# A change to a kernel

A Trainium2 kernel in raw Bass. Each change is traced through the code before it is run; then its result is given, and at the end why.

## The inputs

From the reference program:

~~~python
D_MODEL = 1024
BATCH = 1
SEQ = 256
DEPTH = 2
HEAD_DIM = 64
BLOCK = 128
ROPE_THETA = 10000.0
EPS = 1e-6
A_HEADS = 8
IDX_HEADS = 4
IDX_DIM = 64
TOPK_MAX = 256
B_Q_HEADS = 8
B_KV_HEADS = 2
WINDOW = 128
C_HEADS = 8
A_WIDTH = A_HEADS * HEAD_DIM
B_WIDTH = B_Q_HEADS * HEAD_DIM
B_KV_WIDTH = B_KV_HEADS * HEAD_DIM
C_WIDTH = C_HEADS * HEAD_DIM
SPLIT_SIZES = (
    A_WIDTH, A_WIDTH, A_WIDTH, A_WIDTH,
    IDX_HEADS * IDX_DIM, IDX_DIM, IDX_HEADS,
    B_WIDTH, B_KV_WIDTH, B_KV_WIDTH, B_WIDTH,
    C_WIDTH, C_WIDTH, C_WIDTH, C_WIDTH,
    D_MODEL, D_MODEL, D_MODEL,
)
D_IN = int(sum(SPLIT_SIZES))
SPLIT_OFFSETS = [int(o) for o in np.cumsum(SPLIT_SIZES)[:-1]]
CTX_LEN = 256
GRID_W = 64
N_MIXERS = 4
GROUP_W = D_MODEL // N_MIXERS
D_MIX = GROUP_W * N_MIXERS
HG_DK = 64
HG_DV = 64
HG_HEADS = GROUP_W // HG_DV
HG_CHUNK = 64
GA_HEADS = GROUP_W // HEAD_DIM
GA_KV = GA_HEADS // 2
DF_V = 64
DF_QK = DF_V // 2
DF_HEADS = GROUP_W // DF_V
WN_KV = WN_HEADS // 2
def setup_inputs(seed=0):
    out = dict(first_inputs(seed))
    for name, value in second_inputs(seed + 1).items():
        if name != "x":
            out[name + "_2"] = value
    return out
def setup_inputs(seed=0):
    import zlib
    import numpy as np
    out = dict(_drawn_inputs(seed))
    spreads = {}
    factors = {'norm_g': 8.0,
     'b_ada': 7.13,
     'sinks': 8.0,
     'w_br_a': 3.265,
     'w_br_b': 3.764,
     'final_g': 2.832,
     'ctx_2': 4.631,
     'b_ada_2': 8.0,
     'hg_lb_logits_2': 8.0,
     'hg_norm_g_2': 45.002,
     'ga_q_norm_g_2': 8.0,
     'ga_k_norm_g_2': 22.012,
     'df_lambda_2': 8.0,
     'df_subln_g_2': 64.0,
     'wn_sink_2': 64.0}
    for name, (base, spread) in spreads.items():
        noise = np.random.default_rng([zlib.crc32(name.encode()), seed]).standard_normal(out[name].shape)
        drawn = base * np.exp(spread * noise) if base else spread * noise
        out[name] = __import__('jax').numpy.asarray(drawn.astype(out[name].dtype))
    for name, factor in factors.items():
        out[name] = (out[name] * factor).astype(out[name].dtype)
    return out
~~~

## The kernel

This version passes the check below. Parts that the changes do not touch are left out, as marked.

~~~python
from contextlib import ExitStack
import numpy as np
import concourse.bass as bass
from concourse import mybir
F32 = mybir.dt.float32
U32 = mybir.dt.uint32
ALU = mybir.AluOpType
ACT = mybir.ActivationFunctionType
AX = mybir.AxisListType
P = 128
D = 1024
T = 256
KB = D // P
HD = 64
DEPTH = 2
TOPK = T // 4
# ... lines 17 to 23 stand in the diff
W_SCALE = 4 ** -0.5 * 64 ** -0.5
ALPHA = (2.0 * DEPTH) ** 0.25
LAM_INIT = [0.8 - 0.6 * float(np.exp(-0.3 * l)) for l in range(DEPTH)]
# ... lines 27 to 36 left out
    def __init__(self, kind, qt, maps, keys, seq=0):
        self.kind, self.qt, self.maps, self.keys, self.seq = kind, qt, maps, keys, seq
# ... lines 39 to 45 left out
    for kind in ("G", "N"):
# ... lines 47 to 57 left out
def has_unit(item):
    return item[0] in UNIT_KINDS and not (item[0] == "out" and item[2] == (1,))
def weave(jobs, fill):
# ... lines 61 to 64 left out
    for n in range(jobs + 2):
# ... lines 66 to 69 left out
        if n >= 2:
            s.append(("mix", n - 2))
        if 1 <= n <= jobs:
            s.append(("turn", n - 1))
            more()
# ... lines 75 to 86 stand in the diff
    s = [("start",)]
    s += [proj("iq"), proj("ik"), ("rot", "iq", 0), proj("bv"), ("rot", "ik", 0), proj("bq", 0),
          ("dots", 0), proj("bq", 1), ("rot", "bq", 0), ("dots", 1), proj("cq", 0), ("rot", "bq", 1),
          proj("cq", 1), proj("ck", 0)]
    fill = [[proj("ck", 1)], [proj("cv", 0)], [proj("cv", 1)],
            [proj("aq", 0)], [proj("aq", 1), ("rot", "aq", 0)], [proj("ak", 0), ("rot", "aq", 1)],
            [proj("ak", 1), ("rot", "ak", 0)], [proj("av", 0), ("rot", "ak", 1)], [proj("av", 1)]]
    fill += [[proj("gate", i)] for i in range(6)] + [[proj("m", i)] for i in range(4)]
    s += weave(len(JOBS_ONE), fill) + [i for f in fill for i in f]
    s += [("gates",), ("sig", 0)]
# ... lines 97 to 104 stand in the diff
    start = [proj("ff", 0, (1, 0) if ctx_out else both), proj("fb"), proj("hq", 0, own), proj("hi"),
             proj("kk"), ("sq", "bk"), proj("vv"), ("rot", "nk", 0), ("norm", "bk"), proj("bq", 0, own), ("sq", "bq"),
             ("decay",), ("rot", "bk", 0), proj("fv"), ("norm", "bq")]
# ... lines 108 to 128 left out
    jobs = weave(len(jobs_two(ctx_out)), fill)
    s = start + jobs + [i for f in fill for i in f]
    if ctx_out:
        at = max(s.index(("mix", last_differential(jobs_two(True), 0))), s.index(("gate", 0, 0))) + 1
        s[at + 4:at + 4] = [("gate", 0, 1)]
        s[at + 3:at + 3] = [("norm", "f0")]
        s[at:at] = [("sq", "f0")]
# ... lines 136 to 156 stand in the diff
        self.name, self.script, self.reps, self.layer, self.jobs = name, script, reps, layer, jobs
        kinds = [i[0] for i in script]
        n = {}
        events = sum(self.events(i) for i in script)
        units = sum(map(has_unit, script))
        for b in range(BANKS):
            n[f"full{b}"] = n[f"drained{b}"] = len(range(b, events, BANKS))
        for s in range(RING):
            n[f"landed{s}"] = 16 * len(range(s, units, RING))
        for q in ("logits_ready", "exps_done", "probs_ready", "turned", "turns_copied", "mixed", "y_copied"):
            n[q] = len(jobs)
        n["maxed"] = softmaxes(jobs, len(jobs))
        n["rope_done"] = kinds.count("rot")
        n["soft_ready"] = n["sticks_done"] = n["clamped"] = sum(j.kind == "C" for j in jobs)
# ... lines 171 to 177 stand in the diff
        n["dots_ready"] = n["relu_done"] = n["picked"] = kinds.count("dots")
        n["gates_done"], n["y_ready"] = (1, 3) if one else (0, kinds.count("gate"))
        n["sig_done"] = kinds.count("sig")
# ... lines 181 to 189 left out
    def events(self, item):
        kind = item[0]
        if kind == "proj":
# ... lines 193 to 198 stand in the diff
            Section("finale", FINALE), Section("two0", script_two(True), 1, 0, jobs_two(True)),
            Section("two1", script_two(False), 1, 1, jobs_two(False))]
# ... lines 201 to 207 stand in the diff
        self.base = dict(STARTS)
        self.links = 0
    def at(self, name, k):
        count = self.base.get(name, 0) + self.L * self.sec.per.get(name, 0) + k
        assert not isinstance(count, int) or count > 0, (name, k)
        return count
    def fills(self, e):
        return self.at(f"full{e % BANKS}", e // BANKS + 1)
    def linked(self):
        self.n += 1
        return self.links + self.L * self.per_pass + self.n
    def items(self):
        e = u = 0
        self.first, self.unit = {}, {}
# ... lines 222 to 229 stand in the diff
    def run(self, body):
        for sec in SECTIONS:
            self.sec, self.n, self.L = sec, 0, 0
            self.per_pass = LOOP_LINKS.get(self.chain, 0)
# ... lines 234 to 248 left out
        at = f % (2 * q)
# ... lines 250 to 266 left out
def constants():
    eye = np.eye(P, dtype=np.float32)
    i, j = np.indices((P, P))
    common = [eye, np.ones((P, P)), (i // HD == j // HD) * 1.0, -np.ones((P, P)), np.where(i >= j, -1.0, 0.0)]
# ... lines 271 to 274 left out
    one = [rope_matrix(HD, False), np.cos(ang), np.sin(ang), *causal, *[c + np.float32(NEG) for c in causal], swa[1]]
    two = [rope_matrix(HD, True), rope_matrix(HD // 2, True)]
# ... lines 277 to 284 left out
ONE_B, ONE_G, ONE_SINK, ONE_COND, ONE_W = 0, 24, 32, 40, 40 + KB * CONDS
TWO_B, TWO_G, TWO_BETA, TWO_LB, TWO_HN, TWO_QN, TWO_KN, TWO_SUB, TWO_SINK, TWO_LAM, TWO_W = (
    0, 24, 32, 40, 44, 45, 46, 47, 48, 52, 180)
class Memory:
    def __init__(self, sb, psum):
        self.ring = sb("ring", [P, RING, KB * 256])
        self.x = sb("x", [P, 2, KB, T])
        self.u = sb("u", [P, 2, KB, T])
        self.S = sb("S", [P, 2, 1024])
        self.PT = sb("PT", [P, 2, 1024])
        self.raw = sb("raw", [P, 2, 512])
        self.turned = sb("turned", [P, 2, 512])
        self.rs = sb("rs", [P, 512])
# ... lines 298 to 304 stand in the diff
        self.eps = sb("eps", [P, 2])
        self.stat = sb("stat", [P, 2, 5, 8])
        self.small = sb("small", [P, 64])
# ... lines 308 to 314 stand in the diff
        def cut(sizes):
            at, out = 0, {}
            for q, n in sizes:
                out[q] = region[:, at:at + n]
# ... lines 319 to 321 left out
        blocks = lambda a: a.rearrange("p (b t) -> p b t", t=T)
# ... lines 323 to 325 left out
        self.one = {q: blocks(a) if q in ("aq", "ak", "iq", "ik", "bq", "cq", "ck", "gate", "m", "y", "product") else a
                    for q, a in r.items()}
        self.one["av"] = r["av"].rearrange("p (t n) -> p t n", t=2)
# ... lines 329 to 345 stand in the diff
        self.two["fv"] = r["fv"].rearrange("p (k n) -> p k n", n=256)
        self.two["bv"] = r["bv"].rearrange("p (k n) -> p k n", n=128)
        self.two["nv"] = r["nv"].rearrange("p (k n) -> p k n", n=128)
        self.two["bk"] = r["bk"].rearrange("p (s t) -> p s t", s=2)
# ... lines 350 to 357 left out
                   "cos32": t[:, 768:1024], "sin32": t[:, 1024:1280], "window": [t[:, 1280:1792], t[:, 1792:2304]]}
        self.levels = {m: t[:, 2304 + i * P:2304 + (i + 1) * P].bitcast(U32) for i, m in enumerate(LEVELS[1:-1])}
        self.bank = [psum(f"event{b}", [P, 512]) for b in range(BANKS)]
# ... lines 361 to 369 stand in the diff
    return [i[1:] for i in sec.script if i[0] == "rot"]
def value_of(mem, one, job, m, kt):
    b, part = job.maps[m]
# ... lines 373 to 383 left out
def alternate(job):
# ... lines 385 to 387 left out
    half = len(order) // 2
    return [p for pair in zip(order[:half], order[half:]) for p in pair]
def shares_values(job):
    return job.kind in ("B", "G", "N")
def job_blocks(job):
    return [(m * job.keys + kt * P) for m, _, _ in heads_of(job) for kt in range(job.keys // P)]
def program(nc, dram):
    with ExitStack() as ctx:
        mem = Memory(lambda n, s: ctx.enter_context(nc.sbuf_tensor(n, s, F32)),
# ... lines 397 to 403 stand in the diff
        def _(eng):
            stream(eng, sems, mem, dram)
        @block.tensor
# ... lines 407 to 409 left out
        def _(eng):
            scalar(eng, sems, mem, dram)
# ... lines 412 to 417 left out
def bank_semaphores(sems):
    return [sems[f"full{b}"] for b in range(BANKS)], [sems[f"drained{b}"] for b in range(BANKS)]
# ... lines 420 to 422 left out
    return sum(s.reps * unit_count(s) for s in SECTIONS[:SECTIONS.index(sec)])
ROWS = sum(s.reps * unit_count(s) for s in SECTIONS)
def latest(*events):
# ... lines 426 to 432 stand in the diff
    for u in range(RING):
        eng.dma_start(mem.ring[:, u, :], dram["w"][u]).then_inc(sems[f"landed{u}"], 16)
    def body(w, sec):
        units = [(item, e, n) for n, (item, e) in enumerate((i, e) for i, e, u in w.items() if has_unit(i))]
        row = first_row(sec) + w.L * len(units)
        if sec.name == "prologue":
            eng.dma_start(mem.x[:, 0, :, :], dram["x"]).then_inc(sems["x0_in"], 16)
        if sec.name == "finale":
            eng.wait_ge(sems["squares_ready"], w.at("squares_ready", 0))
            eng.dma_start(mem.tables[:, 0:3200], dram["two"]).then_inc(sems["tables_in"], 16)
        for item, e, u in units:
# ... lines 444 to 454 stand in the diff
                eng.wait_ge(full[last % BANKS], w.fills(last))
            slot = u % RING
            eng.dma_start(mem.ring[:, slot, :], dram["w"][row + n]).then_inc(sems[f"landed{slot}"], 16)
        if sec.name == "one":
            eng.wait_ge(sems["squares_ready"], w.at("squares_ready", 4))
            eng.dma_start(mem.par[:, :], dram["par"][w.L + 1]).then_inc(sems["params_in"], 16)
        if sec.name == "prologue":
            eng.dma_start(mem.tables[:, 0:1664], dram["one"]).then_inc(sems["tables_in"], 16)
            eng.dma_start(mem.fin_g[:, :], dram["final_g"]).then_inc(sems["rest_in"], 16)
            eng.dma_start(mem.x[:, 1, :, :], dram["ctx"]).then_inc(sems["rest_in"], 16)
            eng.dma_start(mem.par2[:, :, :], dram["par2"]).then_inc(sems["rest_in"], 16)
    w.run(body)
    eng.wait_ge(sems["x_normed"], w.at("x_normed", 0))
    eng.dma_start(dram["out"], mem.x[:, 0, :, :]).then_inc(sems["stored"], 16)
    eng.wait_ge(sems["stored"], 16)
def tensor(eng, sems, mem):
    full, drained = bank_semaphores(sems)
    mine = sems["pe_links"]
    mm = eng.matmul
    c = mem.common
    def body(w, sec):
        one = sec.name == "one"
# ... lines 477 to 482 left out
        for item, e, u in w.items():
            kind = item[0]
            if kind in UNIT_KINDS and kind != "mv":
# ... lines 486 to 514 stand in the diff
                bank = mem.bank[e % BANKS]
                for k in range(KB):
                    if k % 2 == 0:
                        eng.wait_ge(sems["squares_ready"], w.at("squares_ready", k // 2 + 1))
                    ins = mm(bank[:, 0:T], c["ones"], mem.u[:, 0, k, :], start=k == 0, stop=k == KB - 1)
                ins.then_inc(full[e % BANKS], 1)
            elif kind == "proj":
                _, name, i, seqs = item
                for n, q in enumerate(seqs):
                    if not one and q not in seen:
                        eng.wait_ge(sems["u_ready"], w.at("u_ready", 1 - q if sec.name == "two0" else q - 1))
# ... lines 526 to 541 left out
                    ins.then_inc(full[(e + n) % BANKS], 1)
            elif kind == "rot":
# ... lines 544 to 555 left out
                for ev in latest(e - BANKS, *raw_events):
                    eng.wait_ge(drained[ev % BANKS], w.fills(ev))
                mm(mem.bank[e % BANKS][:, 0:width], R, mem.raw[:, r % 2, 0:width], start=True, stop=True).then_inc(full[e % BANKS], 1)
# ... lines 559 to 618 left out
            elif kind == "turn":
                n, job = item[1], sec.jobs[item[1]]
                eng.wait_ge(sems["probs_ready"], w.at("probs_ready", n + 1))
                S = mem.S[:, n % 2, :]
# ... lines 623 to 636 left out
            elif kind == "mix":
# ... lines 638 to 645 left out
                elif n == 0 or job.kind == "F" and sec.jobs[n - 1].kind != "F":
                    ev = w.first[("proj", "vv" if n == 0 else "fv", 0, (0, 1))]
# ... lines 648 to 670 left out
            elif kind == "merge":
                _, br, half = item
# ... lines 673 to 709 left out
            elif kind == "level":
# ... lines 711 to 713 left out
                if m == 0:
                    ev = w.first[next(i for i in sec.script if i[:2] == ("proj", "hq"))] + q
                    eng.wait_ge(drained[ev % BANKS], w.fills(ev))
                ops = buf["ops"][:, p % 2]
# ... lines 718 to 739 left out
            elif kind == "state":
                ev = w.first[("khatT",)] + 1
# ... lines 742 to 753 left out
            elif kind == "hout":
                q = item[1]
                if q == 0:
                    p = preps.index((0, "qc"))
                    eng.wait_ge(sems["ops_ready"], w.at("ops_ready", p + 1))
                    ev = w.first[("state",)]
                    eng.wait_ge(drained[ev % BANKS], w.fills(ev))
# ... lines 761 to 773 left out
                for b, to, at in spots if q == 0 else []:
                    for d in range(2):
                        for s in range(2):
                            part = slice(HD * s, HD * s + HD)
                            ins = mm(bank[part, at], buf["state"][part, d, b, :],
                                     buf["ops"][part, p % 2, d, b, to * P:(to + 1) * P], start=False, stop=d == 1,
                                     skip_group_check=True)
                ins.then_inc(full[e % BANKS], 1)
            elif kind in ("mean", "var"):
                q = item[1]
                if kind == "mean":
                    ev = w.first[("out", 3, (q,))]
                    eng.wait_ge(drained[ev % BANKS], w.fills(ev))
# ... lines 787 to 793 left out
                ins.then_inc(full[e % BANKS], 1)
    eng.wait_ge(sems["consts_in"], 16)
    Walk(eng, "pe_links").run(body)
def scalar(eng, sems, mem, dram):
    full, drained = bank_semaphores(sems)
    mine = sems["act_links"]
    act = eng.activation
    def body(w, sec):
        one = sec.name == "one"
# ... lines 803 to 807 left out
        if sec.name == "two0":
            eng.wait_ge(sems["small_a"], 2)
            act(mem.small[:, 8:16], mem.small[:, 0:8], ACT.Exp)
            act(mem.small[:, 20:24], mem.small[:, 16:20], ACT.Exp).then_inc(sems["small_b"], 1)
        for item, e, u in w.items():
            kind = item[0]
            if kind == "stats":
                eng.wait_ge(full[e % BANKS], w.fills(e))
# ... lines 816 to 818 left out
                eng.wait_ge(sems["rs_ready"], w.at("rs_ready", 1))
            elif kind == "start":
                for k in range(KB):
# ... lines 822 to 831 stand in the diff
                if name in ("av", "bv", "cv", "hi", "fv", "vv"):
                    continue
                for n, q in enumerate(seqs):
                    ev = e + n
                    eng.wait_ge(full[ev % BANKS], w.fills(ev))
# ... lines 837 to 846 left out
                    if one:
                        if (name, i) in ropes:
                            act(raw, bank[:, :], func, scale=scale).then_inc(drained[ev % BANKS], 1)
                            eng.wait_ge(drained[ev % BANKS], w.fills(ev))
                        else:
                            dst = buf[name][:, 2 * i:2 * i + 2, :]
                            act(dst, split2(bank), func, scale=scale).then_inc(drained[ev % BANKS], 1)
                            eng.wait_ge(drained[ev % BANKS], w.fills(ev))
                    elif name == "kk":
# ... lines 856 to 858 left out
                        act(raw_n[:, 0:256] if q == 0 else buf["nk"][:, 1, :], bank[:, 256:512], func)\
                            .then_inc(drained[ev % BANKS], 1)
                        eng.wait_ge(drained[ev % BANKS], w.fills(ev))
                    elif (name, i) in ropes and q == 0:
                        act(raw, bank[:, :], func, scale=scale).then_inc(drained[ev % BANKS], 1)
                        eng.wait_ge(drained[ev % BANKS], w.fills(ev))
                    else:
# ... lines 866 to 870 left out
                        act(dst, split2(bank), func, scale=scale).then_inc(drained[ev % BANKS], 1)
                        eng.wait_ge(drained[ev % BANKS], w.fills(ev))
# ... lines 873 to 879 left out
            elif kind == "logits":
                n, job = item[1], sec.jobs[item[1]]
                eng.wait_ge(sems["turned"], w.at("turned", n - 1))
                S = mem.S[:, n % 2, :]
# ... lines 884 to 892 left out
                else:
                    eng.wait_ge(sems["maxed"], w.at("maxed", softmaxes(sec.jobs, n + 1)))
# ... lines 895 to 916 left out
            elif kind == "gates":
                g = buf["gate"][:, :, :]
                act(g, g, ACT.Silu).then_inc(sems["gates_done"], 1)
# ... lines 920 to 929 left out
            elif kind == "sq":
                eng.wait_ge(sems["normed"], w.at("normed", sqs.index(item[1])))
                if item[1] in ("f0", "f1"):
                    eng.wait_ge(sems["y_copied"], w.at("y_copied", last_differential(sec.jobs, int(item[1][1])) + 1))
                act(split2(mem.rs), norm_source(mem, item[1], ropes), ACT.Square).then_inc(sems["sq_done"], 1)
                eng.wait_ge(sems["sq_done"], w.at("sq_done", sqs.index(item[1]) + 1))
            elif kind == "norm":
                eng.wait_ge(full[e % BANKS], w.fills(e))
# ... lines 938 to 947 left out
            elif kind == "prep" and item[2] != 0:
                p = preps.index(item[1:])
                eng.wait_ge(sems["gaps_ready"], w.at("gaps_ready", p + 1))
                act(buf["gaps"], buf["gaps"], ACT.Exp).then_inc(sems["decays_ready"], 1)
                eng.wait_ge(sems["decays_ready"], w.at("decays_ready", p + 1))
            elif kind == "khatT":
                for d in range(2):
                    eng.wait_ge(full[(e + d) % BANKS], w.fills(e + d))
# ... lines 956 to 958 left out
            elif kind == "hout":
                eng.wait_ge(full[e % BANKS], w.fills(e))
# ... lines 961 to 966 left out
            elif kind == "var":
                q = item[1]
                eng.wait_ge(full[e % BANKS], w.fills(e))
# ... lines 970 to 974 left out
                for k in range(KB):
                    beta = mem.par2[:, sec.layer, TWO_BETA + k:TWO_BETA + k + 1]
                    ins = act(mem.x[:, q, k, :], mem.x[:, q, k, :], ACT.Identity, bias=beta)
                ins.then_inc(sems["x_normed"], 1)
# ... lines 979 to 985 stand in the diff
            .then_inc(sems["squares_ready"], 1)
    Walk(eng, "act_links").run(body)
# ... lines 988 to 992 left out
    return job.kind in ("B", "N")
# ... lines 994 to 1013 left out
def vector(eng, sems, mem):
    full, drained = bank_semaphores(sems)
    mine = sems["dve_links"]
    tt, ts, stt = eng.tensor_tensor, eng.tensor_scalar, eng.scalar_tensor_tensor
    def small_parameters(w):
        s, par = mem.small, mem.par2
# ... lines 1020 to 1034 left out
        eng.memset(s[:, 60:61], 0.0).then_inc(sems["small_a"], 1)
        eng.wait_ge(sems["small_b"], 1)
        e0, e1 = s[:, 8:12], s[:, 12:16]
        tt(s[:, 48:52], e0, e1, ALU.add).then_inc(mine, 1)
# ... lines 1039 to 1047 left out
        tt(s[:, 48:52], s[:, 8:12], s[:, 12:16], ALU.add).then_inc(mine, 1)
# ... lines 1049 to 1051 left out
        ts(s[:, OML:OML + 8], s[:, LB:LB + 8], -1.0, 1.0, ALU.mult, ALU.add).then_inc(mine, 1)
        eng.wait_ge(mine, w.linked())
        for l in range(DEPTH):
            stt(out=s[:, NLAM + l:NLAM + l + 1], in0=s[:, 21 + 2 * l:22 + 2 * l], scalar=-LAM_INIT[l],
                in1=s[:, 20 + 2 * l:21 + 2 * l], op0=ALU.add, op1=ALU.subtract).then_inc(mine, 1)
            eng.wait_ge(mine, w.linked())
            ts(s[:, QN8 + l:QN8 + l + 1], par[:, l, TWO_QN:TWO_QN + 1], HD ** -0.5, None, ALU.mult).then_inc(mine, 1)
            eng.wait_ge(mine, w.linked())
            ts(s[:, SUBG + l:SUBG + l + 1], par[:, l, TWO_SUB:TWO_SUB + 1], 1.0 - LAM_INIT[l], None, ALU.mult).then_inc(mine, 1)
            eng.wait_ge(mine, w.linked())
    def body(w, sec):
        one, l = sec.name == "one", sec.layer
# ... lines 1064 to 1070 left out
        if one:
            eng.wait_ge(sems["params_in"], w.at("params_in", 0))
            tt(mem.mod[:, :, 0], mem.mod_next[:, :, 0], mem.par[:, ONE_B:ONE_B + 24], ALU.add).then_inc(mine, 1)
            eng.wait_ge(mine, w.linked())
            stt(out=mem.gs[:, :], in0=mem.mod[:, KB:2 * KB, 0], scalar=1.0, in1=mem.par[:, ONE_G:ONE_G + KB],
                op0=ALU.add, op1=ALU.mult).then_inc(mine, 1)
            eng.wait_ge(mine, w.linked())
# ... lines 1078 to 1120 stand in the diff
                    stt(out=mem.u[:, 0, k, :], in0=mem.x[:, 0, k, :], scalar=mem.gs[:, k:k + 1],
                        in1=mem.rs[:, 0:T], op0=ALU.mult, op1=ALU.mult).then_inc(sems["u_scaled"], 1)
                    eng.wait_ge(sems["u_scaled"], w.at("u_scaled", k + 1))
# ... lines 1124 to 1130 left out
            elif kind == "proj" and item[1] in (("av", "bv", "cv") if one else ("hi", "fv", "vv")):
                _, name, i, seqs = item
                for n, q in enumerate(seqs):
                    eng.wait_ge(full[(e + n) % BANKS], w.fills(e + n))
# ... lines 1135 to 1146 left out
            elif kind == "rot":
# ... lines 1148 to 1152 left out
                eng.wait_ge(full[e % BANKS], w.fills(e))
                sine = mem.t1["sin"] if one else mem.t2["sin32" if name in ("fq", "fk") else "sin64"]
                dst = mem.turned[:, r % 2, 0:width].rearrange("p (b t) -> p b t", t=T)
                tt(dst, bank[:, 0:width].rearrange("p (b t) -> p b t", t=T), wide(sine, width // T), ALU.mult).then_inc(drained[e % BANKS], 1)
# ... lines 1157 to 1159 left out
            elif kind == "logits":
# ... lines 1161 to 1166 left out
                if mask is None:
                    eng.tensor_reduce(stat[:, 0, 0:nm], mem.LG[:, 0:nm * K].rearrange("p (m k) -> p m k", m=nm),
                                      AX.X, ALU.max).then_inc(mine, 1)
                    eng.wait_ge(mine, w.linked())
                else:
                    for m in range(nm):
# ... lines 1173 to 1175 left out
                        eng.tensor_tensor_reduce(out=logits, in0=logits, in1=mask, scale=1.0, scalar=TAKEN,
                                                 op0=ALU.add, op1=ALU.max, accum_out=stat[:, 0, m:m + 1]).then_inc(mine, 1)
# ... lines 1178 to 1190 left out
            elif kind == "soft":
                n, job = item[1], sec.jobs[item[1]]
                nm, K, stat = len(job.maps), job.keys, mem.stat[:, n % 2]
                S = mem.S[:, n % 2, :]
# ... lines 1195 to 1206 left out
                if job.kind == "F":
# ... lines 1208 to 1210 left out
                    for m in range(0, nm, 2):
                        first = S[:, m * K:(m + 1) * K]
# ... lines 1213 to 1252 left out
            elif kind == "gate":
                q, part = item[1:]
                y, g = buf["y"][:, q], buf["g"][:, q]
                if part == 0:
                    for i in range(4):
                        own = next(j for j in sec.script if j[:3] == ("proj", "g", i))
                        ev = w.first[own] + own[3].index(q)
# ... lines 1260 to 1289 left out
            elif kind == "merge":
                _, br, half = item
# ... lines 1292 to 1310 left out
            elif kind == "out":
                _, i, seqs = item
                for n, q in enumerate(seqs):
                    eng.wait_ge(full[(e + n) % BANKS], w.fills(e + n))
                    for j in range(2):
                        b = 2 * i + j
                        cond = 0 if one else q
# ... lines 1318 to 1332 left out
            elif kind == "decay":
                for q in ("ff", "fb"):
                    ev = w.first[next(i for i in sec.script if i[:2] == ("proj", q))]
# ... lines 1336 to 1363 left out
            elif kind == "prep":
                _, s, m = item
                p = preps.index((s, m))
                ops, gaps = buf["ops"][:, p % 2], buf["gaps"]
# ... lines 1368 to 1372 left out
                ev = w.first[next(i for i in sec.script if i[:2] == ("proj", "hq"))] + (s if m != "khat" else 0)
# ... lines 1374 to 1387 left out
            elif kind == "level":
                _, q, m = item
                for t in range(2):
                    eng.wait_ge(full[(e + t) % BANKS], w.fills(e + t))
# ... lines 1392 to 1401 left out
            elif kind == "state":
                eng.wait_ge(full[e % BANKS], w.fills(e))
                eng.tensor_copy(buf["state"].rearrange("p d b n -> p (d b n)"), bank[:, 0:256]).then_inc(drained[e % BANKS], 1)
                eng.wait_ge(drained[e % BANKS], w.fills(e))
            elif kind == "mean":
                q = item[1]
                eng.wait_ge(full[e % BANKS], w.fills(e))
                mean = mem.turned[:, q, 0:T]
                ts(mean, bank[:, 0:T], 1.0 / D, None, ALU.mult).then_inc(drained[e % BANKS], 1)
                eng.wait_ge(drained[e % BANKS], w.fills(e))
                tt(mem.x[:, q], mem.x[:, q], wide(mean, KB), ALU.subtract).then_inc(sems["centred"], 1)
# ... lines 1413 to 1422 left out
    def pick_keys(w, qt):
# ... lines 1424 to 1426 left out
        ts(mem.small[:, 0:4], o["bv"][:, qt, P:P + 4], W_SCALE, None, ALU.mult).then_inc(mine, 1)
        eng.wait_ge(mine, w.linked())
        for h in range(4):
            at = 512 * (h % 2) + h // 2 * K
            stt(out=score, in0=mem.PT[:, qt, at:at + K], scalar=mem.small[:, h:h + 1],
                in1=score if h else mem.t1["causal"][qt], op0=ALU.mult, op1=ALU.add).then_inc(mine, 1)
# ... lines 1433 to 1439 left out
            eng.wait_ge(mine, w.linked())
        tt(work, work, score, ALU.not_equal).then_inc(mine, 1)
        eng.wait_ge(mine, w.linked())
# ... lines 1443 to 1448 stand in the diff
    Walk(eng, "dve_links").run(body)
def pool(eng, sems, mem):
    full, drained = bank_semaphores(sems)
    mine = sems["pool_links"]
    tt = eng.tensor_tensor
    def strict(t):
        v = t[:, 0:1024].rearrange("p (s n) -> p s n", s=4)[:, :, 0:P]
        return eng.affine_select(out=v, in_=v, compare_op=ALU.is_gt, fill=0.0, base=0, pattern=[[0, 4], [1, P]],
                                 channel_multiplier=-1)
    def body(w, sec):
        one = sec.name == "one"
# ... lines 1460 to 1464 left out
        for item, e, u in w.items():
            kind = item[0]
            if kind == "rot":
# ... lines 1468 to 1471 left out
                shape = lambda a: a[:, r % 2, 0:width].rearrange("p (b t) -> p b t", t=T)
# ... lines 1473 to 1475 left out
                tt(shape(mem.raw), shape(mem.raw), wide(cosine, width // T), ALU.mult).then_inc(mine, 1)
# ... lines 1477 to 1488 left out
                tt(dst, shape(mem.raw), shape(mem.turned), ALU.add).then_inc(sems["rope_done"], 1)
# ... lines 1490 to 1504 left out
            elif kind == "prep" and item[2] != 0:
# ... lines 1506 to 1509 left out
                gaps = buf["gaps"]
                if m in ("khat", "qc"):
                    F, G = buf["FG"][:, 1 if m == "khat" else 0, 0], buf["FG"][:, 1 if m == "khat" else 0, 1]
                    ends = lambda a: a[:, :, T:T + 1].broadcast_to([P, 2, T])
                    if m == "khat":
                        tt(gaps[:, 0], ends(F), F[:, :, 1:T + 1], ALU.subtract).then_inc(mine, 1)
# ... lines 1516 to 1542 left out
def unit_of(sec, item, layer, w):
    kind = item[0]
# ... lines 1545 to 1548 left out
        at = {"prologue": 0, "one": 1 + layer, "two0": 3}[sec.name]
        name, l = order[at]
        return cols(w[name][l], span(item[1] * 256, 256))
    if sec.name == "one":
        if kind == "merge":
            _, br, half = item
# ... lines 1555 to 1578 left out
def kernel(**inputs):
# ... lines 1580 to 1582 left out
    blocks = lambda a: a.reshape(-1, P).T
# ... lines 1584 to 1605 left out
    dram = {q: nc.dram_tensor("in_" + q, a.shape, F32, kind="ExternalInput").ap() for q, a in arrays.items()}
    dram["out"] = nc.dram_tensor("out", (P, KB, T), F32, kind="ExternalOutput").ap()
# ... lines 1608 to 1610 left out
~~~

## The check

Each version is built for the chip and then run in the instruction-level simulator with its race detector on. The run must end, and the outputs must be finite and agree with the reference within bounds. A version can fail by a data race, a semaphore race, a deadlock, NaN or inf, wrong values, a read of memory that it has not written, or a refusal by the build. The simulator fills memory that was never written with NaN and refuses most reads of bytes that still belong to an earlier tile.

## Change 1, to the kernel above

~~~diff
--- before.py
+++ after.py
@@ -17,7 +17,7 @@
 RING = 5
 BANKS = 3
 CONDS = 2
-DIRECT = 6
+STRIPS = 4
 CREDIT = 2
 NEG = -1e30
 TAKEN = -3e38
@@ -75,12 +75,13 @@
     return s
 def modulate(s, at, lag):
     out = []
-    later = [min(a + lag, ([*at, len(s)])[i + 1], len(s) - 1) for i, a in enumerate(at)]
-    second = [min(a + lag // 4, b) for a, b in zip(at, later)]
     for n, item in enumerate(s):
-        out += [item] + [("mv", i) for i, a in enumerate(second) if at[i] < a == n] \
-            + [("ada", i) for i, a in enumerate(later) if a == n] + [("mva", i) for i, a in enumerate(at) if a == n] \
-            + [("mv", i) for i, a in enumerate(second) if at[i] == a == n]
+        out.append(item)
+        for g, a in enumerate(at):
+            if a == n:
+                out += [("mva", 2 * g), ("mva", 2 * g + 1)]
+            if a + lag == n:
+                out.append(("ada", g))
     return out
 def script_one():
     proj = lambda name, i=0: ("proj", name, i, (0,))
@@ -97,8 +98,8 @@
     s += [proj("m", i) for i in range(4, 8)] + [("sig", 1), ("merge", 0, 0), ("merge", 0, 1)]
     s += [proj("m", i) for i in range(8, 12)] + [("sig", 2), ("merge", 1, 0), ("merge", 1, 1)]
     s += [("merge", 2, 0), ("merge", 2, 1)] + [("out", i, (0,)) for i in range(4)]
-    beside = [n for n, i in enumerate(s) if i[:2] == ("proj", "m") or i[0] == "merge"]
-    return modulate(s, beside[3:15], 3) + [("stats",)]
+    heavy = [n for n, i in enumerate(s) if i[0] in ("proj", "merge", "out")]
+    return modulate(s, heavy[5::7][:6], 2) + [("stats",)]
 def script_two(ctx_out):
     both, own = (0, 1), (0, 1) if ctx_out else (0,)
     proj = lambda name, i=0, seqs=both: ("proj", name, i, seqs)
@@ -136,21 +137,20 @@
         last = len(jobs_two(True)) - 1
         s.insert(s.index(("mix", last)), ("out", 1, (0,)))
         s.insert(s.index(("mix", last - 1)), ("out", 0, (0,)))
-        step = len(jobs) // 10
-        s = modulate(s, [len(start) + step * i for i in range(10)], 8)
+        step = len(jobs) // 6
+        s = modulate(s, [len(start) + step * i for i in range(6)], 3)
         s += [("sq", "f1"), ("out", 2, (0,)), ("norm", "f1"), ("gate", 1, 1), ("out", 3, (0,))]
         end = [("out", 0, (1,)), ("mean", 0), ("out", 1, (1,)), ("out", 2, (1,)), ("var", 0), ("out", 3, (1,))]
-        s += modulate_end(end)
+        s += end
         return s + [("mod", 1), ("feed", 0, "next"), ("mean", 1), ("var", 1), ("feed", 1, "next")]
     s += [("sq", "f0"), ("norm", "f0"), ("gate", 0, 1)]
     return s + [("out", i, own) for i in range(4)] + [("mean", 0), ("var", 0)]
 def last_differential(jobs, seq):
     return max(n for n, j in enumerate(jobs) if j.kind == "F" and j.seq == seq)
-def modulate_end(s):
-    return [s[0], ("mva", 10), s[1], ("mv", 10), s[2], ("ada", 10), ("mva", 11), s[3], ("mv", 11), s[4], ("ada", 11), *s[5:]]
-PROLOGUE = [(q, i + (q == "mv")) for i in range(-1, 12) for q in ("mv", "ada") if 0 <= i + (q == "mv") < 12]
-PROLOGUE = [j for i in PROLOGUE for j in ([("mva", i[1]), i] if i[0] == "mv" else [i])]
-PROLOGUE.insert(24, ("stats",))
+PROLOGUE = [("mva", 0), ("mva", 1)]
+for _g in range(1, 6):
+    PROLOGUE += [("mva", 2 * _g), ("mva", 2 * _g + 1), ("ada", _g - 1)]
+PROLOGUE += [("stats",), ("ada", 5)]
 FINALE = [("mod", 0), ("feed", 1), ("final",)]
 class Section:
     def __init__(self, name, script, reps=1, layer=0, jobs=()):
@@ -171,7 +171,6 @@
         one = name == "one"
         n["params_in"] = 16 if one or name == "prologue" else 0
         n["cond_ready"] = int(one or name == "prologue")
-        n["sums_ready"] = kinds.count("mv")
         n["rs_ready"] = kinds.count("stats")
         n["u_scaled"] = KB if one else 0
         n["u_ready"] = KB if one else kinds.count("feed")
@@ -193,6 +192,8 @@
             return len(item[3])
         if kind == "out":
             return len(item[2])
+        if kind == "mva":
+            return item[1] % 2
         return {"ada": 1, "stats": 1, "rot": 1, "merge": 2, "norm": 1, "level": 2, "khatT": 2, "state": 1,
                 "hout": 1, "mean": 1, "var": 1}.get(kind, 0)
 SECTIONS = [Section("prologue", PROLOGUE), Section("one", script_one(), DEPTH, 0, JOBS_ONE),
@@ -201,7 +202,7 @@
 STARTS = {"rope_done": CREDIT, "normed": 1, "x_normed": 1, "ops_ready": 1}
 for _q in ("logits_ready", "exps_done", "probs_ready", "turned", "turns_copied", "mixed", "y_copied"):
     STARTS[_q] = CREDIT
-LOOP_LINKS = {"dve_links": 196, "act_links": 8, "pool_links": 8}
+LOOP_LINKS = {"dve_links": 100, "act_links": 8, "pool_links": 8}
 class Walk:
     def __init__(self, eng, chain):
         self.eng, self.chain = eng, chain
@@ -222,8 +223,8 @@
         for item in self.sec.script:
             self.first[item] = e
             self.unit[item] = u
-            if item[0] == "mv" or item[0] == "out" and not has_unit(item):
-                self.unit[item] = self.unit[("mva", item[1]) if item[0] == "mv" else ("out", item[1], (0,))]
+            if item[0] == "out" and not has_unit(item):
+                self.unit[item] = self.unit[("out", item[1], (0,))]
             yield item, e, self.unit[item]
             e += self.sec.events(item)
             u += has_unit(item)
@@ -298,7 +299,9 @@
         self.mod = sb("mod", [P, 24, CONDS])
         self.mod_next = sb("mod_next", [P, 24, CONDS])
         self.gs = sb("gs", [P, KB])
-        self.cond = sb("cond", [P, KB, CONDS])
+        self.cond_raw = sb("cond_raw", [P, KB, CONDS])
+        self.cond = sb("cond", [P, KB, 32])
+        self.strips = sb("strips", [P, 512])
         self.par = sb("par", [P, ONE_W])
         self.par2 = sb("par2", [P, DEPTH, TWO_W])
         self.fin_g = sb("fin_g", [P, KB])
@@ -308,7 +311,7 @@
         self.credit = sb("credit", [P, 16])
         self.consts = sb("consts", [P, 5 * P])
         self.tables = sb("tables", [P, 3200])
-        REGION = 23312
+        REGION = 22800
         region = sb("region", [P, REGION])
         self.common = {q: self.consts[:, i * P:(i + 1) * P] for i, q in enumerate(SQUARES)}
         self.ones_col = self.common["ones"][:, 0:1]
@@ -329,17 +332,15 @@
         self.one["cv"] = r["cv"].rearrange("p (t n) -> p t n", t=2)
         self.one["bv"] = r["bv"].rearrange("p (t n) -> p t n", t=2)
         self.merged = blocks(region[:, 0:2048])
-        self.one["sums"] = region[:, 2048:3072].rearrange("p (i v n) -> p i v n", i=2, v=CONDS)
         t = self.tables
         c = {"R": t[:, 0:128], "cos": t[:, 128:384], "sin": t[:, 384:640], "causal": [t[:, 640:768], t[:, 768:1024]],
              "causal2": [t[:, 1024:1152], t[:, 1152:1408]], "swa": [t[:, 640:768], t[:, 1408:1664]]}
         self.t1 = c
         r = cut([("ff", 1024), ("fb", 1024), ("hq", 1024), ("FG", 2 * 2 * 2 * 258), ("hi", 1024), ("bq", 1024),
                  ("bk", 512), ("bv", 512), ("nq", 1024), ("nk", 512), ("nv", 512), ("fq", 1024), ("fk", 1024),
-                 ("fv", 1024), ("y", 4096), ("att", 2048), ("gaps", 1024), ("ops", 2048), ("state", 256), ("sums", 256 * CONDS)])
+                 ("fv", 1024), ("y", 4096), ("att", 2048), ("gaps", 1024), ("ops", 2048), ("state", 256)])
         sq = lambda a: a.rearrange("p (s b t) -> p s b t", s=2, t=T)
         self.two = {q: sq(r[q]) for q in ("ff", "fb", "hq", "bq", "nq", "fq", "y")}
-        self.two["sums"] = r["sums"].rearrange("p (i v n) -> p i v n", i=1, v=CONDS)
         self.two["g"] = sq(region[:, 0:4096])
         self.two["FG"] = r["FG"].rearrange("p (s d b t) -> p s d b t", s=2, d=2, t=258)
         self.two["hi"] = r["hi"].rearrange("p (k n) -> p k n", n=256)
@@ -361,9 +362,6 @@
         self.LG = psum("logits", [P, 1024])
         self.TR = psum("turns", [P, 1024])
         self.out = psum("mixed_out", [P, 512])
-def sums_of(mem, sec, i):
-    sums = (mem.two if sec.name == "two0" else mem.one)["sums"]
-    return sums[:, i % sums.shape[1]]
 def wide(ap, n):
     return ap.unsqueeze(1).broadcast_to([P, n, ap.shape[-1]])
 def rope_of(sec):
@@ -397,7 +395,7 @@
                      lambda n, s: ctx.enter_context(nc.psum_tensor(n, s, F32)))
         names = sorted({q for sec in SECTIONS for q in sec.per}) + [
             "pe_links", "dve_links", "act_links", "pool_links", "consts_in", "cond_in", "x0_in", "rest_in", "tables_in", "stored",
-            "small_a", "small_b"]
+            "small_a", "small_b", "cond_zeroed"]
         sems = {q: ctx.enter_context(nc.semaphore(q)) for q in names}
         block = ctx.enter_context(nc.Block())
         @block.sync
@@ -426,7 +424,7 @@
     return sorted({e % BANKS: e for e in sorted(events)}.values())
 def stream(eng, sems, mem, dram):
     full, drained = bank_semaphores(sems)
-    eng.dma_start(mem.cond[:, :, :], dram["cond"]).then_inc(sems["cond_in"], 16)
+    eng.dma_start(mem.cond_raw[:, :, :], dram["cond"]).then_inc(sems["cond_in"], 16)
     w = Walk(eng, None)
     eng.dma_start(mem.consts[:, :], dram["common"]).then_inc(sems["consts_in"], 16)
     eng.dma_start(mem.par[:, :], dram["par"][0]).then_inc(sems["params_in"], 16)
@@ -444,11 +442,8 @@
             n = u + RING if u + RING < len(units) else len(units) + u % RING
             if first_row(sec) + (sec.reps - 1) * len(units) + n >= ROWS:
                 continue
-            if sec.name == "prologue":
-                last = w.first[("ada", item[1])]
-                eng.wait_ge(full[last % BANKS], w.fills(last))
-            elif item[0] == "mva":
-                eng.wait_ge(sems["sums_ready"], w.at("sums_ready", item[1] + 1))
+            if item[0] == "mva":
+                eng.wait_ge(full[e % BANKS], w.fills(e))
             else:
                 again = item[:2] + ((1,),)
                 last = w.first[again] if again in w.first else e + sec.events(item) - 1
@@ -486,29 +481,28 @@
                 slot = u % RING
                 eng.wait_ge(sems[f"landed{slot}"], w.at(f"landed{slot}", 16 * (u // RING + 1)))
                 wt = mem.ring[:, slot, :]
-            if kind == "ada":
-                i, prologue = item[1], sec.name == "prologue"
-                if not prologue:
-                    eng.wait_ge(sems["sums_ready"], w.at("sums_ready", i + 1))
+            if kind == "mva":
+                i = item[1]
+                if i == 0:
+                    eng.wait_ge(sems["cond_ready"], w.at("cond_ready", 0 if sec.name == "two0" else 1))
+                if i % 2 == 0 and (sec.name != "prologue" or e >= BANKS):
+                    eng.wait_ge(drained[e % BANKS], w.fills(e - BANKS))
+                bank, half = mem.bank[e % BANKS], slice(256 * (i % 2), 256 * (i % 2) + 256)
+                for k in range(KB):
+                    j = k % STRIPS
+                    ins = mm(bank[32 * j:32 * j + 32, half], mem.cond[:, k, :], wt[:, k * 256:(k + 1) * 256],
+                             start=i % 2 == 0 and k < STRIPS, stop=i % 2 == 1 and k >= STRIPS, skip_group_check=True,
+                             tile_position=(0, 32 * j))
+                if i % 2 == 1:
+                    ins.then_inc(full[e % BANKS], 1)
+            elif kind == "ada":
+                ev = w.first[("mva", 2 * item[1] + 1)]
+                eng.wait_ge(drained[ev % BANKS], w.fills(ev))
                 if sec.name != "prologue" or e >= BANKS:
                     eng.wait_ge(drained[e % BANKS], w.fills(e - BANKS))
                 bank = mem.bank[e % BANKS]
-                if prologue:
-                    slot = w.unit[("mv", i)] % RING
-                    eng.wait_ge(sems["cond_ready"], w.at("cond_ready", 1))
-                    eng.wait_ge(sems[f"landed{slot}"], w.at(f"landed{slot}", 16 * (w.unit[("mv", i)] // RING + 1)))
-                    for j in range(2):
-                        for k in range(DIRECT, KB):
-                            at = k * 256 + j * P
-                            mm(bank[:, j * CONDS:j * CONDS + 1], mem.ring[:, slot, at:at + P], mem.cond[:, k, 0:1],
-                               start=j == 0 and k == DIRECT, stop=False, skip_group_check=True)
-                    eng.wait_ge(sems["sums_ready"], w.at("sums_ready", i + 1))
-                    for j in range(2):
-                        ins = mm(bank[:, j * CONDS:j * CONDS + 1], sums_of(mem, sec, i)[:, 0, j * P:(j + 1) * P],
-                                 c["ones"][:, 0:1], start=False, stop=True, skip_group_check=True)
-                else:
-                    ins = mm(bank[:, :], c["ones"], sums_of(mem, sec, i).rearrange("p v n -> p (v n)"),
-                             start=True, stop=True)
+                for b in range(4):
+                    ins = eng.transpose(bank[:, b * P:(b + 1) * P], mem.strips[:, b * P:(b + 1) * P], c["ident"])
                 ins.then_inc(full[e % BANKS], 1)
             elif kind == "stats":
                 eng.wait_ge(drained[e % BANKS], w.fills(e - BANKS))
@@ -822,10 +816,11 @@
                     eng.wait_ge(sems["u_scaled"], w.at("u_scaled", k + 1))
                     act(mem.u[:, 0, k, :], mem.u[:, 0, k, :], ACT.Identity, bias=mem.mod[:, k, 0:1]).then_inc(sems["u_ready"], 1)
                     eng.wait_ge(sems["u_ready"], w.at("u_ready", k + 1))
-                eng.wait_ge(sems["sums_ready"], w.at("sums_ready", 0))
+                for b in range(BANKS):
+                    eng.wait_ge(drained[b], w.at(f"drained{b}", 0))
                 eng.wait_ge(sems["params_in"], w.at("params_in", 0))
-                act(mem.cond[:, :, :].rearrange("p k c -> p (k c)"), mem.par[:, ONE_COND:ONE_COND + KB * CONDS],
-                    ACT.Silu).then_inc(sems["cond_ready"], 1)
+                act(mem.cond[:, :, 0:CONDS],
+                    mem.par[:, ONE_COND:ONE_COND + KB * CONDS].rearrange("p (k c) -> p k c", c=CONDS), ACT.Silu).then_inc(sems["cond_ready"], 1)
                 eng.wait_ge(sems["cond_ready"], w.at("cond_ready", 1))
             elif kind == "proj":
                 _, name, i, seqs = item
@@ -979,7 +974,8 @@
                 eng.wait_ge(sems["x_normed"], w.at("x_normed", q + 1))
     eng.wait_ge(sems["cond_in"], 16)
     eng.wait_ge(sems["small_a"], 1)
-    act(mem.cond[:, :, :], mem.cond[:, :, :], ACT.Silu).then_inc(sems["cond_ready"], 1)
+    eng.wait_ge(sems["cond_zeroed"], 1)
+    act(mem.cond[:, :, 0:CONDS], mem.cond_raw[:, :, :], ACT.Silu).then_inc(sems["cond_ready"], 1)
     eng.wait_ge(sems["x0_in"], 16)
     for i in range(4):
         act(mem.u[:, 0, 2 * i:2 * i + 2, :], mem.x[:, 0, 2 * i:2 * i + 2, :], ACT.Square)\
@@ -1078,43 +1074,17 @@
         for item, e, u in w.items():
             kind = item[0]
             bank = mem.bank[e % BANKS]
-            if kind == "ada":
-                i = item[1]
+            if kind == "mva" and item[1] % 2 == 1:
                 eng.wait_ge(full[e % BANKS], w.fills(e))
-                if sec.name == "prologue":
-                    eng.tensor_copy(mem.mod_next[:, 2 * i:2 * i + 2, 0],
-                                    bank[:, 0:2 * CONDS].rearrange("p (b c) -> p b c", c=CONDS)[:, :, 0])\
-                        .then_inc(drained[e % BANKS], 1)
-                    eng.wait_ge(drained[e % BANKS], w.fills(e))
-                else:
-                    own = sums_of(mem, sec, i).rearrange("p v (b n) -> p (v b) n", n=P)
-                    tt(own, bank[:, :].rearrange("p (g n) -> p g n", n=P), wide(mem.common["ident"], 2 * CONDS),
-                       ALU.mult).then_inc(drained[e % BANKS], 1)
-                    eng.wait_ge(drained[e % BANKS], w.fills(e))
-                    for v in range(CONDS):
-                        ins = eng.tensor_reduce(mem.mod_next[:, 2 * i:2 * i + 2, v], own[:, 2 * v:2 * v + 2, :], AX.X, ALU.add)
-                    ins.then_inc(mine, 1)
-                    eng.wait_ge(mine, w.linked())
-            elif kind in ("mva", "mv"):
-                i, slot = item[1], u % RING
-                if kind == "mva" and i == 0 and (one or sec.name == "prologue"):
-                    eng.wait_ge(sems["cond_ready"], w.at("cond_ready", 1))
-                eng.wait_ge(sems[f"landed{slot}"], w.at(f"landed{slot}", 16 * (u // RING + 1)))
-                blocks = DIRECT if sec.name == "prologue" else KB
-                for k in range(blocks // 2) if kind == "mva" else range(blocks // 2, blocks):
-                    wk = mem.ring[:, slot, k * 256:(k + 1) * 256]
-                    for v in range(1 if sec.name == "prologue" else CONDS):
-                        total, factor = sums_of(mem, sec, i)[:, v, :], mem.cond[:, k, v:v + 1]
-                        if k == 0:
-                            ins = ts(total, wk, factor, None, ALU.mult)
-                        else:
-                            ins = stt(out=total, in0=wk, scalar=factor, in1=total, op0=ALU.mult, op1=ALU.add)
-                    if k < blocks - 1:
-                        ins.then_inc(mine, 1)
-                        eng.wait_ge(mine, w.linked())
-                if kind == "mv":
-                    ins.then_inc(sems["sums_ready"], 1)
-                    eng.wait_ge(sems["sums_ready"], w.at("sums_ready", i + 1))
+                eng.tensor_copy(mem.strips[:, :], bank[:, :]).then_inc(drained[e % BANKS], 1)
+                eng.wait_ge(drained[e % BANKS], w.fills(e))
+            elif kind == "ada":
+                g = item[1]
+                eng.wait_ge(full[e % BANKS], w.fills(e))
+                parts = bank[:, :].rearrange("p (b j n) -> p b n j", b=4, j=STRIPS)
+                eng.tensor_reduce(mem.mod_next[:, 4 * g:4 * g + 4, :], parts[:, :, 0:CONDS, :], AX.X, ALU.add)\
+                    .then_inc(drained[e % BANKS], 1)
+                eng.wait_ge(drained[e % BANKS], w.fills(e))
             elif kind == "start":
                 eng.wait_ge(sems["rs_ready"], w.at("rs_ready", 0))
                 for k in range(KB):
@@ -1443,6 +1413,7 @@
         pick = o["pick"][:, 0:P] if qt == 0 else o["pick"][:, P:P + T]
         stt(out=pick, in0=work, scalar=-NEG, in1=mem.t1["causal2"][qt], op0=ALU.mult, op1=ALU.add).then_inc(sems["picked"], 1)
         eng.wait_ge(sems["picked"], w.at("picked", qt + 1))
+    eng.memset(mem.cond[:, :, :], 0.0).then_inc(sems["cond_zeroed"], 1)
     eng.memset(mem.eps[:, 0:1], 1e-6)
     eng.memset(mem.eps[:, 1:2], 1e-5).then_inc(sems["small_a"], 1)
     eng.wait_ge(sems["consts_in"], 16)
~~~

### Trace

1. The hunks, in order.
   - `DIRECT` goes and `STRIPS = 4` arrives.
   - `modulate` now emits a pair of `mva` items per group, with `ada` after `lag` items.
   - `script_one` and `script_two` use 6 groups, with lags 2 and 3. `modulate_end` goes.
   - `PROLOGUE` is rebuilt.
   - The `sums_ready` count goes, and `events` gives odd `mva` items one event.
   - `dve_links` per pass goes from 196 to 100, and the `mv` unit alias goes.
   - Memory gains `cond_raw`, a wider `cond` [P, 8, 32] and `strips` [P, 512]. `region` loses 512 columns and both `sums` views.
   - The semaphore `cond_zeroed` is added.
   - The stream waits on `full` for `mva`.
   - The tensor engine gets column-tiled matmuls for `mva` and four transposes for `ada`.
   - The scalar engine writes `cond[:, :, 0:CONDS]`.
   - The vector engine copies the bank to `strips`, reduces into `mod_next`, and memsets `cond`.

2. Link count. In section one the old code had 12 units. `mva` linked 4 times (k = 0..3), `mv` 3 times (k = 4..6) and `ada` once, so 8 per unit and 96 in all. 196 - 96 = 100. The new `mva` and `ada` branches use `drained`, not `mine`. The constant agrees.

3. Space. `cond` grows from 16 to 256 columns, `cond_raw` adds 16, `strips` adds 512 and `region` drops 512. Net growth is 256 columns, or 1 KiB per partition. The growth is small.

4. Event numbers in the prologue. The script runs mva0, mva1, mva2, mva3, ada0, mva4, mva5, ada1, and so on, up to mva10, mva11, ada4, stats, ada5. Even `mva` items have 0 events, so a pair shares one number. The pair (0,1) is event 0, (2,3) is event 1, ada0 is event 2, (4,5) is event 3 and ada1 is event 4. The total is 6 + 6 + 1 = 13, and `full` and `drained` are both counted from the same function.

5. Ring. Could the stream block itself on `full` at e? Unit 0 shares event 0 with unit 1, and the first five DMAs fill slots 0 to 4 in advance. Event 0 therefore needs only slots 0 and 1. Later pairs need units u and u+1, whose loads follow earlier units' waits. Twelve `mva` units remain, as before, and each refill follows the matmuls that read its slot. This closes.

6. Matmul of a pair. The stationary operand is `cond[:, k, :]` (128 by 32), the moving operand is 128 by 256, and the output is bank partitions 32j..32j+31, matching `tile_position=(0, 32 * j)`.
   - For i even, k = 0..3 start in quadrants 0..3 and k = 4..7 accumulate.
   - For i odd, nothing starts. The Trainium skill's PSUM page says a starting matmul clears the written bits of the whole 2 KiB bank in its quadrant. Columns 256..511 therefore have clear bits, k = 0..3 overwrite, and k = 4..7 add.
   - The sums are right and all 512 columns are written on 128 partitions.

7. Who writes `cond` columns 2..31? `eng.memset(mem.cond[:, :, :], 0.0)` increments `cond_zeroed`. The scalar engine waits for 1 before its Silu, and the tensor engine waits for `cond_ready` 1. Later Silus touch only columns 0 and 1, after waits for every bank's `drained`. These cover the earlier matmuls, because a drained bank implies its `full`. This closes.

8. Reduction. After the transposes, column b*128 + 32j + c holds condition c of partial sum j for output block b. `parts[:, :, 0:CONDS, :]` is [P, 4, 2, 4] and reduces over j to [P, 4, 2], which matches `mod_next[:, 4 * g:4 * g + 4, :]`. Group g covers columns 512g to 512g+511, so the block index agrees.

9. `strips` is a single buffer. Is the copy for group g+1 held back until the transposes for group g have read it?
   - In section one, pairs stand 7 heavy items apart and `ada` comes within 2 items. The vector engine's `ada` waits for the transposes' `full` before the next copy, so that section closes. In two0 the step is len(jobs)//6 against a lag of 3; the length of `jobs` depends on omitted lines.
   - In the prologue the order differs: `PROLOGUE += [("mva", 2 * _g), ("mva", 2 * _g + 1), ("ada", _g - 1)]`. Group 1's pair precedes ada0.

10. The first trip, on both engines.
    - Vector at mva1 waits for full0 = 1, copies bank 0 to `strips`, and raises drained0 to 1. At mva3 it waits only for full1 = 1, then runs `eng.tensor_copy(mem.strips[:, :], bank[:, :])` from bank 1. Only after that does it reach ada0 and wait for full2 = 1.
    - Tensor issues the matmuls of mva0 to mva3, raising full1 at the end. At ada0 it waits for drained0 = 1, through `ev = w.first[("mva", 1)]` = 0. Since e = 2 is below `BANKS`, no further wait follows. Four transposes then read `mem.strips`.
    - Group 1's write depends on full1, which precedes the transposes on the tensor queue. The transposes depend on drained0, which precedes group 1's copy. Neither waits for the other.

11. Does another semaphore close that gap? drained1 is awaited by later users of bank 1, not by ada0. full2 comes after the transposes but is awaited on the vector engine only after the second copy. The stream and scalar waits gate neither instruction. The gap stays open.

12. A middle trip and the last. At ada1 (event 4, bank 1) the tensor engine waits for event 1's drain, for both the source and the bank, while the vector engine copies event 3 as soon as full0 reaches 2. At ada4, the copy of pair (10,11) is likewise free of the transposes. Each of ada0 to ada4 has this overlap. ada5 has no later pair in the section.

13. Remaining places. The transposes write four disjoint 128-column blocks of a drained bank. The operands are SBUF into PSUM for the tensor engine, and the vector engine reads PSUM with one input; both are allowed. The engines are independent and order only through semaphores, as the Trainium skill's overview states, so queue positions on two engines give nothing here.

14. Weighing. The unordered write and read of `strips` at mva3 against ada0 is reached at the start of the run, on every schedule. Wrong modulation values would follow from the same place, since group 0's transposes may see group 1's sums, but the missing order is met first. No build refusal, deadlock or unwritten read was found in the printed lines. The forecast is a data race on SBUF.

Verdict before the run: it fails with a data race (chance of passing: 4 in 100).

### Result

The version failed with a data race.

~~~text
RaceCondition: Single-core race (core 0)
WRITE(strips) without proper synchronization with prior op READ(strips) which is PE instruction #33, but this WRITE is only synchronized with PE instructions through #32.
Prior Instruction I-754 :  PE Matmult wait:S[drained0]>=1 out=[dt.float32@event2_set:[[512, 128], [1, 128]]] in=[dt.float32@consts_set:[[640, 128], [1, 128]], dt.float32@strips_set:[[512, 128], [1, 128]]] start_tensor_calc=True stop_tensor_calc=True is_transpose=True tile_size=(128, 128) tile_position=(0, 0) 
Current Instruction I-6275 : DVE TensorCopy wait:S[full1]>=1 out=[dt.float32@strips_set:[[512, 128], [1, 512]]] in=[dt.float32@event1_set:[[512, 128], [1, 512]]]  update:S[drained1]++1
~~~

## Trying a fix

Step 10 found this: the message's READ is PE #33, an ada0 transpose into `event2`, and its WRITE the group 1 copy waiting only for `full1`. The vector engine must pass ada0's `full` wait before that copy; reordering `PROLOGUE` supplies this for every group, without a second `strips` buffer.

~~~diff
--- before.py
+++ after.py
@@ -150,5 +150,5 @@
 PROLOGUE = [("mva", 0), ("mva", 1)]
 for _g in range(1, 6):
-    PROLOGUE += [("mva", 2 * _g), ("mva", 2 * _g + 1), ("ada", _g - 1)]
+    PROLOGUE += [("ada", _g - 1), ("mva", 2 * _g), ("mva", 2 * _g + 1)]
 PROLOGUE += [("stats",), ("ada", 5)]
 FINALE = [("mod", 0), ("feed", 1), ("final",)]
~~~

Each transpose group now raises `full` before the vector engine's next copy into `strips`. There are still 13 events and 12 units; stats stays event 11 and ada5 event 12, so later bases hold. The tensor engine waits only for the earlier pair's drain, so no cycle appears. Remaining risks are a fault hidden behind the first race, likely in two0, and the tolerance of values. Chance of passing: 83 in 100.

The patched version passed the check.

The run confirms that the fault is gone in the simulator; the patched version was not run on a chip. The patch cures it and gives up issuing the next pair's matmuls ahead of the previous group's transposes in the prologue. The forecast's "waits only for the earlier pair's drain" is false: under `e >= BANKS` the tensor engine also waits for the drain of event `e - BANKS`, besides ring and condition waits.

## Why change 1 failed

Engines order against each other only through semaphores, which the Trainium skill's architecture overview states. Before the change, the prologue also ran one group ahead, but `sums` had two slots chosen by `i % 2`. The vector engine passed the `full` wait of group i before it wrote group i + 2 into the same slot. The change kept the run-ahead with one buffer.

A chip would be exposed too: the copy and the transposes both become free at about the end of the same matmuls, so group 0 could be transposed from group 1's sums. No chip run was made.

The trace in hindsight. The forecast was right. Step 10 decided it, and step 11 ruled out `drained1` and `full2` as guards. Steps 2, 4 and 12 hold as well: 96 links removed, 13 events, and ada0 to ada4 exposed. The two0 part of step 9 rested on left-out lines. The patched version leaves that section alone and passed, which settles the doubt for the simulator. The wrong values in step 14 come from the same hazard, and the patched version does not have it.

To carry over. When a change stages several groups through one single buffer and software-pipelines the script, check that the next group's write is ordered, by a wait of its own, by an earlier wait on its engine or through a chain of waits, after the previous group's last read on the other engine. Check this separately in every section that orders the items its own way.
